# A change to a kernel

A Trainium2 kernel in raw Bass for eight cores. Each change is traced through the code before it is run; then its result is given, and at the end why.

## The inputs

From the reference program:

~~~python
D_MODEL = 1024
BATCH = 1
SEQ = 1024
DEPTH = 1
CHUNK = 64
EPS = 1e-6
SSM_HEADS = 16
SSM_HEAD_DIM = 64
SSM_WIDTH = SSM_HEADS * SSM_HEAD_DIM
SSM_GROUPS = 2
D_STATE = 128
SSM_CONV = 4
XBC_WIDTH = SSM_WIDTH + 2 * SSM_GROUPS * D_STATE
ATTN_HEADS = 16
KV_HEADS = 4
HEAD_DIM = 64
ATTN_WIDTH = ATTN_HEADS * HEAD_DIM
KV_WIDTH = KV_HEADS * HEAD_DIM
WINDOW = 128
WINDOW_CHUNKS = WINDOW // CHUNK
ROPE_DIMS = HEAD_DIM // 4
ROPE_THETA = 500000.0
MIX_WIDTH = SSM_WIDTH + ATTN_WIDTH
IN_WIDTH = SSM_WIDTH + XBC_WIDTH + SSM_HEADS + ATTN_WIDTH + 2 * KV_WIDTH
D_FF = 2816
FFN_CONV = 3
kernel_name = 'hymba_ssd_swa_sink_convglu_block'
_drawn_inputs = setup_inputs
def setup_inputs(seed: int = 0) -> dict:
    key = jax.random.key(seed)
    ks = jax.random.split(key, 20)
    f32 = jnp.float32
    x = jax.random.normal(ks[0], (BATCH, SEQ, D_MODEL), f32)
    offset = jax.random.randint(ks[1], (BATCH, 1), 0, 1024) * CHUNK
    positions = (offset + jnp.arange(SEQ)[None, :]).astype(jnp.int32)
    norm_mix = 1.0 + 0.02 * jax.random.normal(ks[2], (DEPTH, D_MODEL), f32)
    w_in = jax.random.normal(ks[3], (DEPTH, D_MODEL, IN_WIDTH), f32) * D_MODEL ** -0.5
    conv_w = jax.random.normal(ks[4], (DEPTH, SSM_CONV, XBC_WIDTH), f32) * SSM_CONV ** -0.5
    conv_b = 0.02 * jax.random.normal(ks[5], (DEPTH, XBC_WIDTH), f32)
    dt0 = jnp.exp(jax.random.uniform(ks[6], (DEPTH, SSM_HEADS), f32, np.log(1e-3), np.log(1e-1)))
    dt_bias = dt0 + jnp.log(-jnp.expm1(-dt0))
    a_log = jnp.log(jax.random.uniform(ks[7], (DEPTH, SSM_HEADS), f32, 1.0, 16.0))
    d_skip = 1.0 + 0.1 * jax.random.normal(ks[8], (DEPTH, SSM_HEADS), f32)
    ssm_norm = 1.0 + 0.02 * jax.random.normal(ks[9], (DEPTH, SSM_WIDTH), f32)
    q_norm = 1.0 + 0.02 * jax.random.normal(ks[10], (DEPTH, HEAD_DIM), f32)
    k_norm = 1.0 + 0.02 * jax.random.normal(ks[11], (DEPTH, HEAD_DIM), f32)
    sinks = 0.5 * jax.random.normal(ks[12], (DEPTH, ATTN_HEADS), f32)
    w_out = jax.random.normal(ks[13], (DEPTH, MIX_WIDTH, D_MODEL), f32) * MIX_WIDTH ** -0.5
    norm_ffn = 1.0 + 0.02 * jax.random.normal(ks[14], (DEPTH, D_MODEL), f32)
    w_ffn_in = jax.random.normal(ks[15], (DEPTH, D_MODEL, 2 * D_FF), f32) * D_MODEL ** -0.5
    ffn_conv_w = jax.random.normal(ks[16], (DEPTH, FFN_CONV, D_FF), f32) * FFN_CONV ** -0.5
    ffn_conv_b = 0.02 * jax.random.normal(ks[17], (DEPTH, D_FF), f32)
    w_ffn_out = jax.random.normal(ks[18], (DEPTH, D_FF, D_MODEL), f32) * D_FF ** -0.5
    return {'x': x, 'positions': positions, 'norm_mix': norm_mix, 'w_in': w_in,
            'conv_w': conv_w, 'conv_b': conv_b, 'dt_bias': dt_bias, 'a_log': a_log,
            'd_skip': d_skip, 'ssm_norm': ssm_norm, 'q_norm': q_norm, 'k_norm': k_norm,
            'sinks': sinks, 'w_out': w_out, 'norm_ffn': norm_ffn, 'w_ffn_in': w_ffn_in,
            'ffn_conv_w': ffn_conv_w, 'ffn_conv_b': ffn_conv_b, 'w_ffn_out': w_ffn_out}
def setup_inputs(seed=0):
    import zlib
    import numpy as np
    out = dict(_drawn_inputs(seed))
    spreads = {}
    factors = {'norm_mix': 2.829,
     'conv_b': 2.997,
     'ssm_norm': 4.523,
     'q_norm': 8.0,
     'k_norm': 8.0,
     'sinks': 8.0,
     'norm_ffn': 4.507,
     'ffn_conv_b': 6.382,
     'd_skip': 40.526}
    for name, (base, spread) in spreads.items():
        noise = np.random.default_rng([zlib.crc32(name.encode()), seed]).standard_normal(out[name].shape)
        drawn = base * np.exp(spread * noise) if base else spread * noise
        out[name] = __import__('jax').numpy.asarray(drawn.astype(out[name].dtype))
    for name, factor in factors.items():
        out[name] = (out[name] * factor).astype(out[name].dtype)
    return out
~~~

## The kernel

This version passes the check below. Parts that the changes do not touch are left out, as marked.

~~~python
from contextlib import ExitStack
import numpy as np
import concourse.bass as bass
from concourse import mybir
F32 = mybir.dt.float32
F32R = mybir.dt.float32r
I32 = mybir.dt.int32
ACT = mybir.ActivationFunctionType
ALU = mybir.AluOpType
AX = mybir.AxisListType
NCORES = 8
P = 128
L = 1024
D = 1024
NK = D // P
NT = L // P
EPS = 1e-6
PASSES = ("hi", 0), ("hi", 1), ("lo", 0)
SSM_H, SSM_P, SSM_G, STATE, SSM_CONV = 16, 64, 2, 128, 4
# ... lines 20 to 22 left out
ROPE = HD // 4
RH = ROPE // 2
# ... lines 25 to 29 left out
D_FF = 2816
NF = D_FF // P
FFN_CONV = 3
BIG = 1e30
OWN = L // NCORES
HALO = FFN_CONV - 1
NE = OWN + HALO
E0 = L - NE
KEY0 = L - 2 * P
NKEY = L - KEY0
QPAD = 8
NQ, QC0 = OWN + QPAD, L - OWN - QPAD
CC0 = E0 - 4
NC_ = L - CC0
NCH = 256
NCHUNK = L // NCH
# ... lines 46 to 59 stand in the diff
BLOCKS = [("B", g) for g in range(SSM_G)] + [("x", j) for j in range(NK)]
UNITS = WINDOWS + BLOCKS + [("attn", m) for m in range(NK)] + [("ssm", m) for m in range(NK)] + FFN_ORDER
# ... lines 62 to 68 stand in the diff
                  ("ffn_b", NF), ("gq", 1), ("gq_pair", 1), ("gk", 1), ("gk_pair", 1), ("dskip", NK), ("valid", NT), ("inv_freq", 1),
                  ("sink", 8), ("sink_halo", 1), ("dt_bias", SSM_H), ("a_log", SSM_H), ("key_mask", CHUNK)):
    VEC[_name] = slice(_n, _n + _w)
    _n += _w
NVEC = _n
CST, _n = {}, 0
for _name, _w in (("ident", P), ("ones", P), ("upto", P), ("after", P), ("pair", P), ("half", 2), ("cap6", NE), ("cap7", NE)):
    CST[_name] = slice(_n, _n + _w)
    _n += _w
NCST = _n
def slot(u):
# ... lines 80 to 85 stand in the diff
        self.eng, self.sem, self.n = eng, sem, 0
    def link(self, ins, meanwhile=lambda: None):
        ins.then_inc(self.sem, 1)
        self.n += 1
        meanwhile()
        self.eng.wait_ge(self.sem, self.n)
# ... lines 92 to 95 left out
def share(nc, ctx, *groups):
    size = lambda group: sum(-(-int(np.prod(shape[1:])) // 8) * 8 for _, shape, _ in group)
    most, out = max(size(g) for g in groups), {}
    for n, group in enumerate(groups):
        last = n == len(groups) - 1
        with ExitStack() as brief:
            stack = ctx if last else brief
            for name, shape, dt in group:
                out[name] = stack.enter_context(nc.sbuf_tensor(name, shape, dt))
            if last and size(group) < most:
                ctx.enter_context(nc.sbuf_tensor(f"rest_of_{group[0][0]}", [P, most - size(group)], F32))
    return out
def build():
# ... lines 109 to 116 left out
    w_d = dram_in("w", [NU, P, D])
    out_d = nc.dram_tensor("out", [OWN, D], F32, kind="ExternalOutput").ap()
    ctx = ExitStack()
    sb = lambda name, shape, dt=F32: ctx.enter_context(nc.sbuf_tensor(name, shape, dt))
    sem = lambda name: ctx.enter_context(nc.semaphore(name))
    vec, cst = sb("vec_sb", [P, NVEC]), sb("cst_sb", [P, NCST])
    wdt_raw, wdt = sb("wdt_raw", [P, NK, SSM_H]), sb("wdt", [P, NK, 2, SSM_H], F32R)
    raw = [sb(f"raw{n}", [P, D]) for n in range(EARLY_SLOTS)]
    w_hi = [sb(f"w_hi{n}", [P, D], F32R) for n in range(2)]
    w_lo = [sb(f"w_lo{n}", [P, D], F32R) for n in range(2)]
    rs_x = sb("rs_x", [P, L])
    own = share(nc, ctx, [("qT", [P, 8 * NQ], F32), ("kT", [P, 2, NKEY], F32), ("vt", [P, 3, KV_H * HD], F32)],
                [("rs_e0", [P, NE], F32), ("rs_e1", [P, NE], F32), ("x_ext_sb", [P, NK, NE], F32)])
    qT, kT, vt, xn = (own[n] for n in ("qT", "kT", "vt", "x_ext_sb"))
    rs_e = [own[f"rs_e{i}"] for i in range(2)]
    xd = [sb(f"xd{n}", [P, NE]) for n in range(2)]
    CT = sb("CT", [P, SSM_G, NE])
    zy = sb("zy", [P, 2, NK, NE])
    zr, yv = zy[:, 0], zy[:, 1]
    flat3 = lambda ap: ap[:, :, :, :].rearrange("p a b c -> p (a b c)")
    token_rs = sb("token_rs", [P, 1])
    eps, power = sb("eps", [P, 1]), sb("power", [P, 17])
    k_ms, k_rs, q_ms, q_rs = sb("k_ms", [P, 8]), sb("k_rs", [P, 8]), sb("q_ms", [P, 17]), sb("q_rs", [P, 17])
    nsink = sb("nsink", [P, 9])
    top, ntop, sink_arg, sink_exp, row_sum, inv = (sb(n, [P, 17]) for n in ("top", "ntop", "sink_arg", "sink_exp", "row_sum", "inv"))
    t1, t2, t3, t4 = (sb(f"dt_{n}", [P, NT, SSM_H]) for n in range(4))
    dt, dA, wx, ea = sb("dt_sb", [P, NT, SSM_H]), sb("dA", [P, NT, SSM_H]), sb("wx", [P, NT, SSM_H]), sb("ea", [P, SSM_H])
    nacs = sb("nacs", [P, 2, SSM_H])
    scan_size = 2 * NT * P + 2 * 4 * NE + 2 * 2 * NE
    late = share(nc, ctx, [("x_sb", [P, NCHUNK, NK, NCH], F32)],
# ... lines 147 to 154 left out
    xall, W, Ce, prob = ([late[f"{n}{i}"] for i in range(2)] for n in ("xall", "W", "Ce", "prob"))
    three = share(nc, ctx,
                  [("pre", [P, SSM_CONV - 1 + L], F32), ("conv", [P, 2, L], F32), ("bt", [P, PRE_T, SSM_G, STATE], F32),
                   ("cb", [P, SSM_G, 2, NE], F32), ("S", [P, SSM_W], F32), ("acsD0", [SSM_H, 2, NE], F32), ("acsD1", [SSM_H, 2, NE], F32),
# ... lines 159 to 176 stand in the diff
    ident, ones, upto, after, pair, half = (cst[:, CST[n]] for n in ("ident", "ones", "upto", "after", "pair", "half"))
    caps = [cst[:, CST["cap6"]], cst[:, CST["cap7"]]]
    one = lambda name, n=0: vec[:, VEC[name].start + n:VEC[name].start + n + 1]
    tap = lambda b, j: one("conv_w", b * SSM_CONV + j)
# ... lines 181 to 184 left out
    h_chunk = lambda i, part, ks: hT[:, ks, part, chunk_cols(i)] if i else hT_end[:, ks, part, :]
    h_full = x_sb[:, chunk(0)]
    k_half = [slice(0, NK // 2), slice(NK // 2, NK)]
    x_sums = [pu[:, i % 2, 0:NCH] for i in range(NCHUNK)]
    e_sums = pt[:, 0, 0:NE]
    rs_ps = pt[:, 1, 2 * P:3 * P]
    tiles = flat(pt[:, :, :]).rearrange("p (t c) -> p t c", c=P)
    marks = flat(pa[:, 2:, :]).rearrange("p (n c) -> p n c", c=P)
    heads_out = pa[:, 2, :]
    v_tiles = flat(pu[:, :, :]).rearrange("p (n c) -> p n c", c=P)
    k_sums_ps = pu[:, 1, NCH:NCH + 8]
    q_sums_ps = pu[:, 0, 8 * QPAD:8 * QPAD + 17]
    pair_bank = lambda p: pa[:, p % 4, :]
    decay_ps = pu[:, 1, 0:2 * NE]
# ... lines 199 to 206 left out
    pair_ps = [pu[:, 0, 0:8 * QPAD], pa[:, 2, :], pa[:, 3, :]]
    prob_of = [prob[1][:, 0:1, :], prob[0][:, :, :], prob[1][:, :, :]]
    marks_of = [marks[:, 0:1, :], marks, marks]
    vec_in, cst_in, pos_in, wdt_in, xe_in, out_stored = (sem(n) for n in ("vec_in", "cst_in", "pos_in", "wdt_in", "xe_in", "out_stored"))
    x_in = [sem(f"x_in{n}") for n in range(NCHUNK + 1)]
    raw_in = [sem(f"raw_in{n}") for n in range(SLOTS)]
    w_hi_done, w_lo_done, used, split_used, taken = (sem(n) for n in ("w_hi_done", "w_lo_done", "used", "split_used", "taken"))
    eps_set, x_squared, x_scaled, x_halved, x_summed, rms_done, rs_done, h_hi, h_lo = (
        sem(n) for n in ("eps_set", "x_squared", "x_scaled", "x_halved", "x_summed", "rms_done", "rs_done", "h_hi", "h_lo"))
    vector_step, pool_step = sem("vector_step"), sem("pool_step")
    angles, waved = sem("angles"), sem("waved")
    k_sq, k_perm, k_ss, k_ms_done, k_widened, k_rs_turned, k_cos, k_done = (
        sem(n) for n in ("k_sq", "k_perm", "k_ss", "k_ms_done", "k_widened", "k_rs_turned", "k_cos", "k_done"))
    q_sq, q_perm, q_ss, q_ms_done, q_rs_done, q_cos, q_done = (
        sem(n) for n in ("q_sq", "q_perm", "q_ss", "q_ms_done", "q_rs_done", "q_cos", "q_done"))
    v_turned, v_done, c_conv, c_silu = (sem(n) for n in ("v_turned", "v_done", "c_conv", "c_silu"))
    dtw_hi, dtw_lo, dt_mm, dt_copied, dt_turned, dt_abs, dt_exp, dt_one, dt_ln, dA_ready, sums, r_exp, acs_done = (
        sem(n) for n in ("dtw_hi", "dtw_lo", "dt_mm", "dt_copied", "dt_turned", "dt_abs", "dt_exp", "dt_one", "dt_ln", "dA_ready",
                         "sums", "r_exp", "acs_done"))
    s_mm, ntop_done, exp_done, prob_done, prob_turned, probT_done, pv_mm, aT_done = (
        sem(n) for n in ("s_mm", "ntop_done", "exp_done", "prob_done", "prob_turned", "probT_done", "pv_mm", "aT_done"))
    half_done, pre_done, conv_begun, conv_done, silu, turned_x, tile_read, cb_mm, st_mm, st_copied = (
        sem(n) for n in ("half_done", "pre_done", "conv_begun", "conv_done", "silu", "turned_x", "tile_read", "cb_mm", "st_mm", "st_copied"))
    spread_done, decay_mm, seg_done, w_exp, c_exp, W_done, Ce_done, xd_done, y_mm, y_done = (
        sem(n) for n in ("spread_done", "decay_mm", "seg_done", "w_exp", "c_exp", "W_done", "Ce_done", "xd_done", "y_mm", "y_done"))
    z_silu, gated, y_sq, e_added, e_summed, e_rms, e_rs_done, mixS_done = (
        sem(n) for n in ("z_silu", "gated", "y_sq", "e_added", "e_summed", "e_rms", "e_rs_done", "mixS_done"))
# ... lines 234 to 239 stand in the diff
        eng.wait_ge(used, USED[u])
    def wait_raw(eng, u):
        eng.wait_ge(raw_in[slot(u)], 16 * SLOT_COUNT[u])
    def x_dead(eng):
        eng.wait_ge(h_lo, 2 * NCHUNK)
        eng.wait_ge(x_squared, 2 * NCHUNK)
    with ctx, nc.Block() as block:
        @block.sync
        def _(sp):
            def unit(u):
                if BEFORE[u] in SPLIT and slot(u) >= EARLY_SLOTS and u < U_OUT + SLOTS:
                    sp.wait_ge(split_used, NB)
                elif BEFORE[u] in SPLIT:
                    sp.wait_ge(w_lo_done, SPLIT.index(BEFORE[u]) + 1)
                elif BEFORE[u] is not None:
                    wait_used(sp, BEFORE[u])
                sp.dma_start(raw[slot(u)][:, :], w_d[u]).then_inc(raw_in[slot(u)], 16)
# ... lines 257 to 275 left out
            for u in range(EARLY_SLOTS, NU):
# ... lines 277 to 279 left out
                sp.wait_ge((o_left, o_right)[n], 1)
                sp.dma_start(out_d[:, cols], o[:, cols]).then_inc(out_stored, 16)
            sp.wait_ge(out_stored, 32)
        @block.scalar
# ... lines 284 to 292 stand in the diff
                for h in range(2):
                    act.wait_ge(x_in[i + 1 if i else h], 16)
                    nc.scalar.activation(x_sq[i % 2][:, k_half[h]], x_sb[:, chunk(i), k_half[h]], ACT.Square).then_inc(x_squared, 1)
            def h_high(i):
                for h in range(2):
                    act.wait_ge(x_scaled, 2 * i + h + 1)
                    nc.scalar.activation(h_chunk(i, 0, k_half[h]), x_sb[:, chunk(i), k_half[h]], ACT.Copy).then_inc(h_hi, 1)
            def root(dst, sums_):
                return nc.scalar.activation(dst, sums_, ACT.Sqrt, bias=eps[:, :], scale=1.0 / D)
# ... lines 302 to 306 left out
            def gained(dst, src, gain, k, sem_):
                nc.scalar.activation(dst[:, k, :], src[:, k, :], ACT.Copy, scale=one(gain, k)).then_inc(sem_, 1)
            def token_root(n):
                act.wait_ge(e_summed, n + 1)
                root(rs_e[n][:, :], e_sums).then_inc(e_rms, 1)
            def exps(a):
                cs = stat_cols[a]
                act.wait_ge(ntop_done, a + 1)
                for n in range(cs.stop - cs.start):
                    c = slice(cs.start + n, cs.start + n + 1)
                    nc.scalar.activation(prob_of[a][:, n, :], marks_of[a][:, n, :], ACT.Exp, bias=ntop[:, c], scale=q_rs[:, c], accum_out=row_sum[:, c])
                nc.scalar.activation(sink_exp[:, cs], sink_arg[:, cs], ACT.Exp).then_inc(exp_done, 1)
            def copy_probT(a):
                act.wait_ge(prob_turned, a + 1)
                n = 1 if a == 0 else 8
                nc.scalar.activation(probT[:, 0:n, :], marks[:, 0:n, :], ACT.Copy).then_inc(probT_done, 1)
            def conv_begin(b):
# ... lines 324 to 330 left out
                nc.scalar.activation(conv[b % 2][:, :], pre[:, SSM_CONV - 1:], ACT.Identity, bias=one("conv_b", b),
                                     scale=tap(b, SSM_CONV - 1)).then_inc(conv_begun, 1)
# ... lines 333 to 343 left out
            def copy_cb(g):
                act.wait_ge(cb_mm, g + 1)
                nc.scalar.activation(cb[:, g], two(pt[:, 0, 0:2 * NE], NE), ACT.Copy).then_inc(st_copied, 1)
            def copy_state(j):
                act.wait_ge(st_mm, j + 1)
                nc.scalar.activation(S[:, j * P:(j + 1) * P], pt[:, 0, 0:STATE], ACT.Copy).then_inc(st_copied, 1)
            def conv_gate(f):
                act.wait_ge(gate_read, f + 1)
                if f >= 2:
                    act.wait_ge(hidf_done, f - 1)
                nc.scalar.activation(cv[f % 2][:, :], gate_sb[f % 2][:, HALO:], ACT.Identity, bias=one("ffn_b", f),
                                     scale=one("ffn_w", f * FFN_CONV + 2)).then_inc(cv_begun, 1)
            def silu_gate(f):
                act.wait_ge(cv_done, f + 1)
                nc.scalar.activation(cv[f % 2][:, :], cv[f % 2][:, :], ACT.Silu).then_inc(cv_silu, 1)
# ... lines 359 to 366 stand in the diff
            square_x(0)
            square_x(1)
            h_high(1)
            x_root(0)
# ... lines 371 to 378 left out
            nc.scalar.activation(wdt[:, :, 0, :], wdt_raw[:, :, :], ACT.Copy).then_inc(dtw_hi, 1)
# ... lines 380 to 383 left out
            split_hi(0)
            split_hi(1)
            for b in range(2 + NK):
# ... lines 387 to 395 left out
                if b == 1:
                    nc.scalar.activation(ea[:, :], vec[:, VEC["a_log"]], ACT.Exp)
                    act.wait_ge(dt_abs, 1)
                    nc.scalar.activation(t2[:, :, :], t2[:, :, :], ACT.Exp, scale=-1.0).then_inc(dt_exp, 1)
# ... lines 400 to 402 left out
                    nc.scalar.activation(vt[:, :, :], flat(pu[:, :, :])[:, 0:3 * KV_H * HD].rearrange("p (r c) -> p r c", r=3), ACT.Copy).then_inc(v_done, 1)
                if b == 3:
                    wait_used(act, UNIT["z", 7])
# ... lines 406 to 408 left out
                if b == 1:
                    act.wait_ge(sums, 1)
                    nc.scalar.activation(t4[:, 0:PRE_T, :], pt[:, 1, 0:PRE_T * SSM_H].rearrange("p (t h) -> p t h", h=SSM_H), ACT.Exp).then_inc(r_exp, 1)
# ... lines 412 to 414 left out
                if b + 2 < NB:
                    split_hi(b + 2)
# ... lines 417 to 426 left out
            for n, ks in enumerate((range(NK - 1), range(NK - 1, NK))):
# ... lines 428 to 432 left out
                nc.scalar.activation(zr[:, ks.start:ks.stop, :], yv[:, ks.start:ks.stop, :], ACT.Square).then_inc(y_sq, 1)
            split_hi(NB)
            token_root(0)
            for m in range(NK):
# ... lines 437 to 454 stand in the diff
            def inverse_root(dst, src, n):
                c.link(nc.gpsimd.tensor_tensor(dst, src, power[:, 0:n], ALU.pow))
            def add_squares(ks):
                for k in ks:
# ... lines 459 to 462 left out
            def spread_acs(j):
                if j >= 2:
                    pool.wait_ge(decay_mm, j - 1)
                nc.gpsimd.tensor_tensor(acsD[j % 2][:, :, :], over(acsT[:, :], 2), each(cst[0:SSM_H, 2 * j:2 * j + 2], NE), ALU.mult).then_inc(spread_done, 1)
# ... lines 467 to 472 left out
            def skip(j):
# ... lines 474 to 476 left out
                nc.gpsimd.tensor_scalar(xd[j % 2][:, :], conv[j % 2][:, E0:], one("dskip", j), None, ALU.mult).then_inc(xd_done, 1)
            c.link(nc.gpsimd.memset(power[:, :], -0.5))
            for b in range(2 + NK):
                if b == 1:
                    pool.wait_ge(waved, 1)
                    for dst, at, gain in ((k_wave, 0, "gk"), (q_wave, NKEY - NQ, "gq")):
                        nc.gpsimd.tensor_scalar(dst[:, 0], wave[:, 0, at:], one(gain + "_pair"), None, ALU.mult)
                        ins = nc.gpsimd.tensor_scalar(dst[:, 1], wave[:, 1, at:], one(gain), None, ALU.mult)
# ... lines 485 to 505 left out
            pool.dma_start(xn[:, :, :], xe_d).then_inc(xe_in, 16)
# ... lines 507 to 513 left out
                add_squares((m,))
            pool.wait_ge(xn_sq, NK)
            nc.gpsimd.tensor_tensor(zr[:, 0, :], zr[:, 0, :], zr[:, NK - 1, :], ALU.add).then_inc(e_added, 1)
        @block.vector
        def _(dve):
# ... lines 519 to 525 stand in the diff
                for h in range(2):
                    dve.wait_ge(x_squared, 2 * i + h + 1)
                    for k in range(4 * h, 4 * h + 4):
                        ins = nc.vector.tensor_scalar(x_sb[:, chunk(i), k], x_sb[:, chunk(i), k], one("g_mix", k), None, ALU.mult)
                    ins.then_inc(x_scaled, 1)
# ... lines 531 to 534 left out
            def h_low(i, place):
                for h in range(2):
                    dve.wait_ge(h_hi, 2 * place + h + 1)
                    nc.vector.tensor_tensor(h_chunk(i, 1, k_half[h]), x_sb[:, chunk(i), k_half[h]], h_chunk(i, 0, k_half[h]).bitcast(F32), ALU.subtract).then_inc(h_lo, 1)
# ... lines 539 to 578 left out
            def k_finish():
# ... lines 580 to 584 left out
                nc.vector.tensor_tensor(kT[:, :, :], kT[:, :, :], two(pu[:, 0, :], NKEY), ALU.mult).then_inc(k_done, 1)
# ... lines 586 to 646 left out
            def decay_sums():
# ... lines 648 to 651 left out
                nc.vector.tensor_copy(acsT[:, :], pt[0:SSM_H, 1, at:at + NE]).then_inc(acs_done, 1)
                nc.vector.tensor_copy(wx[:, PRE_T:, :], dt[:, PRE_T:, :])
                c.link(nc.vector.tensor_tensor(wx[:, 0:PRE_T, :], t4[:, 0:PRE_T, :], dt[:, 0:PRE_T, :], ALU.mult))
            def take_half(b, n):
                if n:
                    dve.wait_ge(split_used, b + 1)
# ... lines 658 to 662 left out
                nc.vector.tensor_tensor(pre[:, SSM_CONV - 1 + cols.start:SSM_CONV - 1 + cols.stop], pa[:, n, :], rs_x[:, cols], ALU.mult).then_inc(pre_done, 1)
# ... lines 664 to 670 left out
            def read_b(g):
                dve.wait_ge(turned_x, g + 1)
                dve.wait_ge(k_cos, 1)
                nc.vector.tensor_copy(bt[:, :, g, :], tiles[:, 0:PRE_T, :]).then_inc(tile_read, 1)
# ... lines 675 to 694 left out
            def mix_weights(j):
# ... lines 696 to 698 left out
                nc.vector.tensor_tensor(W[j % 2][:, :, :, :], W[j % 2][:, :, :, :], cb[:, g].unsqueeze(2).to_broadcast([P, 2, 2, NE]), ALU.mult).then_inc(W_done, 1)
            def y_add(j):
                dve.wait_ge(y_mm, j + 1)
                dve.wait_ge(xd_done, j + 1)
                nc.vector.tensor_tensor(yv[:, j, :], pu[:, 0, 0:NE], xd[j % 2][:, :], ALU.add).then_inc(y_done, 1)
            def invert_token_rms(n):
                dve.wait_ge(e_rms, n + 1)
# ... lines 706 to 709 left out
            def attn_add(m):
# ... lines 711 to 713 left out
                nc.vector.tensor_tensor(xn[:, m, :], pa[:, m % 4, 0:NE], xn[:, m, :], ALU.add).then_inc(attn_added, 1)
            def ssm_add(m):
                wait_used(dve, UNIT["ssm", m])
                c.link(nc.vector.tensor_tensor(ssm_part[m % 2][:, :], pa[:, m % 4, 0:NE], rs_e[0][:, :], ALU.mult))
                nc.vector.tensor_tensor(xn[:, m, :], ssm_part[m % 2][:, :], xn[:, m, :], ALU.add).then_inc(xn_done, 1)
            def read_gate(f):
                wait_used(dve, UNIT["gate", f])
                if f >= 2:
                    dve.wait_ge(cv_begun, f - 1)
                nc.vector.tensor_tensor(gate_sb[f % 2][:, :], pa[:, f % 2, 0:NE], rs_e[1][:, :], ALU.mult).then_inc(gate_read, 1)
            def convolve_gate(f):
                dve.wait_ge(cv_begun, f + 1)
                for j in (1, 0):
                    ins = nc.vector.scalar_tensor_tensor(cv[f % 2][:, :], gate_sb[f % 2][:, j:j + OWN], one("ffn_w", f * FFN_CONV + j), cv[f % 2][:, :],
                                                         ALU.mult, ALU.add)
                    if j:
# ... lines 730 to 738 stand in the diff
            nc.vector.memset(eps[:, :], EPS).then_inc(eps_set, 1)
            scale_x(0)
            halve_x(0)
            scale_x(1)
# ... lines 743 to 763 left out
            nc.vector.memset(pre[:, 0:SSM_CONV - 1], 0.0)
            dve.wait_ge(dtw_hi, 1)
            nc.vector.tensor_tensor(wdt[:, :, 1, :], wdt_raw[:, :, :], wdt[:, :, 0, :].bitcast(F32), ALU.subtract).then_inc(dtw_lo, 1)
# ... lines 767 to 770 left out
            split_lo(0)
# ... lines 772 to 774 left out
            nc.vector.tensor_tensor(dtT, flat(pt[0:2 * SSM_H, :, :]), rs_x[0:2 * SSM_H, :], ALU.mult).then_inc(dt_copied, 1)
            for b in range(2 + NK):
# ... lines 777 to 816 left out
                if b + 2 < NB:
                    split_lo(b + 2)
# ... lines 819 to 831 left out
            y_add(7)
            dve.wait_ge(y_done, 8)
            gate_y(range(NK - 1, NK))
            split_lo(NB)
# ... lines 836 to 854 stand in the diff
            mm, turn = nc.tensor.matmul, nc.tensor.transpose
            def project(u, ps, tokens, ready=None):
                s = slot(u)
                wait_raw(pe, u)
                for k in range(NK):
                    if ready is not None:
                        pe.wait_ge(ready, k + 1)
                    ins = mm(ps, raw[s][:, k * P:(k + 1) * P], tokens(k), start=k == 0, stop=k == NK - 1)
                ins.then_inc(used, 1)
            def windows(p):
# ... lines 865 to 869 left out
                for u in (2 * p, 2 * p + 1):
                    project(u, pair_bank(p)[:, u % 2 * n:(u % 2 + 1) * n], lambda k: h_full[:, k, c0 - KEY0:c0 - KEY0 + n])
            def sum_x(i):
# ... lines 873 to 877 left out
                for k in range(2):
                    ins = mm(x_sums[i], ones, x_sq[i % 2][:, k], start=k == 0, stop=k == 1)
                ins.then_inc(x_summed, 1)
            def turn_v():
# ... lines 882 to 884 left out
                for r in range(3):
                    for m in range(2):
                        ins = turn(v_tiles[:, 2 * r + m, :], vraw[:, m, r * CHUNK:r * CHUNK + P], ident)
# ... lines 888 to 896 left out
            def k_pairs():
                pe.wait_ge(v_done, 1)
                mm(pu[:, 1, :], pair, flat(kraw[:, :, :]), start=True, stop=True).then_inc(k_perm, 1)
# ... lines 900 to 906 left out
            def q_pairs(a):
                pe.wait_ge(taken, NPAIR)
                pe.wait_ge(k_done, 1)
                mm(pair_ps[a], pair, qraw[:, part_cols(a)], start=True, stop=True).then_inc(q_perm, 1)
# ... lines 911 to 974 left out
            def sum_decays():
# ... lines 976 to 987 left out
                mm(ps[0:SSM_H, n + P:n + 2 * P], cols(PRE_T, PRE_T + 1), ones, start=False, stop=True).then_inc(sums, 1)
            def block_half(b, n):
                weights = {"hi": w_hi[b % 2], "lo": w_lo[b % 2]}
                if n == 0:
                    pe.wait_ge(w_hi_done, b + 1)
# ... lines 993 to 996 left out
                for wt, part_ in PASSES:
                    if wt == "lo" and n == 0:
                        pe.wait_ge(w_lo_done, b + 1)
# ... lines 1000 to 1004 left out
                ins.then_inc(split_used if n else half_done, 1)
# ... lines 1006 to 1029 left out
            def repeat_decays(j):
# ... lines 1031 to 1036 left out
                mm(decay_ps, cst[0:SSM_H, CST["ones"]], flat(acsD[j % 2][:, :, :]), start=True, stop=True).then_inc(decay_mm, 1)
            def scan_out(j):
# ... lines 1039 to 1045 left out
                for h in range(2):
                    rows = slice(h * SSM_P, (h + 1) * SSM_P)
                    ps = pu[rows, 0, 0:NE]
                    mm(ps, xall[j % 2][:, PRE_T, rows], W[j % 2][:, 0, h], start=True, stop=False)
                    mm(ps, xall[j % 2][:, PRE_T + 1, rows], W[j % 2][:, 1, h], start=False, stop=False)
                    ins = mm(ps, S[:, j * P + h * SSM_P:j * P + (h + 1) * SSM_P], Ce[j % 2][:, h], start=False, stop=True)
                ins.then_inc(y_mm, 1)
            def sum_tokens(n):
                pe.wait_ge(e_added, n + 1)
                mm(e_sums, ones, zr[:, 0, :], start=True, stop=True).then_inc(e_summed, 1)
            def attn_out(m):
                if m < 4:
                    pe.wait_ge(aT_done, 3)
                    pe.wait_ge(pre_done, 2 * NB)
                else:
                    pe.wait_ge(attn_added, m - 3)
                project(U_OUT + m, pa[:, m % 4, 0:NE], lambda k: aT[:, k, :])
            def ssm_out(m):
                if m < 4:
                    pe.wait_ge(attn_added, m + 5)
                else:
                    pe.wait_ge(xn_done, m - 3)
                project(UNIT["ssm", m], pa[:, m % 4, 0:NE], lambda k: mixS[:, k, :], None if m else mixS_done)
            def turn_token_rs():
                pe.wait_ge(e_rs_done, 2)
                turn(rs_ps, rs_e[1][:, HALO:], ident).then_inc(rs_turned, 1)
            def turn_xn(m):
                pe.wait_ge(xn_done, m + 1)
                turn(pu[:, m // 4, (m % 4) * P:(m % 4 + 1) * P], xn[:, m, HALO:], ident).then_inc(xn_turned, 1)
            def gate(f):
                if f >= 2:
                    pe.wait_ge(gate_read, f - 1)
# ... lines 1078 to 1099 stand in the diff
            windows(0)
            sum_x(0)
            windows(1)
            windows(2)
# ... lines 1104 to 1160 left out
            scan_out(7)
            for m in range(NK):
                ssm_out(m)
                if m == 0:
# ... lines 1165 to 1180 stand in the diff
    cst = np.zeros((P, NCST), np.float32)
    r = np.arange(P)
    cst[:, CST["ident"]] = np.eye(P)
    cst[:, CST["ones"]] = 1.0
# ... lines 1185 to 1187 left out
    first, second = r[d < RH], r[(d >= RH) & (d < ROPE)]
    cst[first + RH, CST["pair"].start + first] = -1.0
    cst[second - RH, CST["pair"].start + second] = 1.0
    cst[r, CST["half"].start + r // HD] = 1.0
    for t, name in enumerate(("cap6", "cap7")):
        cst[:, CST[name]] = np.where(KEY0 + t * P + r[:, None] <= E0 + np.arange(NE)[None, :], BIG, -BIG)
    return cst
def kernel(x, positions, norm_mix, w_in, conv_w, conv_b, dt_bias, a_log, d_skip, ssm_norm, q_norm, k_norm, sinks, w_out,
           norm_ffn, w_ffn_in, ffn_conv_w, ffn_conv_b, w_ffn_out):
    from concourse.bass_utils import run_bass_kernel_spmd
    arr = lambda a: np.asarray(a)
    w_in, w_out, w_ffn_in, w_ffn_out = (arr(a)[0] for a in (w_in, w_out, w_ffn_in, w_ffn_out))
# ... lines 1200 to 1203 left out
    def by_rows(a):
        return a.reshape(NK, P, P).transpose(1, 0, 2).reshape(P, D)
    units = []
    for kind, n in UNITS:
        cols = slice(n * P, (n + 1) * P)
        if kind == "q":
            units.append(by_rows(w_in[:, Q0 + head_cols[cols]]))
        elif kind in first_col:
            units.append(by_rows(w_in[:, first_col[kind] + n * P:first_col[kind] + (n + 1) * P]))
        elif kind == "attn":
            units.append(by_rows(w_out[SSM_W + head_cols][:, cols]))
        elif kind == "ssm":
            units.append(by_rows(w_out[:SSM_W, cols]))
        elif kind == "down":
            units.append(w_ffn_out[cols])
# ... lines 1219 to 1225 stand in the diff
    by_part = lambda a: arr(a)[0].reshape(-1, P).T
    vec[:, VEC["g_mix"]], vec[:, VEC["g_ffn"]], vec[:, VEC["g_ssm"]] = by_part(norm_mix), by_part(norm_ffn), by_part(ssm_norm)
    blocks = [8, 9, 0, 1, 2, 3, 4, 5, 6, 7, 10, 11]
    cw, cb = arr(conv_w)[0].reshape(SSM_CONV, NBX, P), arr(conv_b)[0].reshape(NBX, P)
    for n, b in enumerate(blocks):
        vec[:, VEC["conv_w"].start + n * SSM_CONV:VEC["conv_w"].start + (n + 1) * SSM_CONV] = cw[:, b].T
        vec[:, VEC["conv_b"].start + n] = cb[b]
    vec[:, VEC["ffn_w"]] = arr(ffn_conv_w)[0].reshape(FFN_CONV, NF, P).transpose(2, 1, 0).reshape(P, NF * FFN_CONV)
# ... lines 1234 to 1238 left out
    vec[:, VEC["dskip"]] = np.repeat(arr(d_skip)[0].reshape(NK, 2), SSM_P, axis=1).T
# ... lines 1240 to 1249 left out
    padded = np.concatenate([np.zeros((L - OWN, D), x.dtype), x])
    pos_padded = np.concatenate([np.zeros(L - OWN, positions.dtype), positions])
    in_maps = []
    for core in range(NCORES):
        xw = padded[core * OWN:core * OWN + L]
        own_vec = vec.copy()
        token = core * OWN - (L - OWN) + np.arange(L)
        own_vec[:, VEC["valid"]] = (token >= 0).astype(np.float32).reshape(NT, P).T
# ... lines 1258 to 1265 left out
~~~

## The check

Each version is built for the chip and then run in the instruction-level simulator with its race detector on. The run must end, and the outputs must be finite and agree with the reference within bounds. A version can fail by a data race, a semaphore race, a deadlock, NaN or inf, wrong values, a read of memory that it has not written, or a refusal by the build. The simulator fills memory that was never written with NaN and refuses most reads of bytes that still belong to an earlier tile. The race detector takes semaphore waits and drains, with what follows from them, as order. Queue order serves between TensorE's matmuls and transposes, except in the row-tile case below; on another engine it does not order a compute instruction's write after an earlier compute instruction's read, whatever the distance. It also counts as data races, when nothing orders them, two engines on one PSUM bank and 32-partition quadrant, reads included; two matmuls from different row tiles of one tiling mode into one bank and quadrant; and two Pool instructions in which different Q7 cores both read or both write the same 16 partitions, the cores being counted from each operand's start partition. A wait on an engine's compute instruction covers its earlier compute instructions. Most reads of SBUF or PSUM bytes last written under another tensor's name are refused, padding included.

## Change 1, to the kernel above

~~~diff
--- before.py
+++ after.py
@@ -46,14 +46,18 @@
 PRE_T = KEY0 // P
 NBX = 2 * SSM_G + NK
 EARLY_SLOTS = 8
-SLOTS = 20
-DOWN_LAG = 1
-FFN_ORDER = []
-for _f in range(NF + DOWN_LAG):
+SLOTS = 18
+GROUP = 4
+NG = -(-NF // GROUP)
+WIDTH = [min(GROUP, NF - g * GROUP) * P for g in range(NG)]
+VALUES = [(g, i) for g in range(NG) for i in range(WIDTH[g] // P)]
+FFN_ORDER = [("gate", 0)] + [("value", i) for i in range(GROUP + 1)]
+for _f in range(1, NF + 1):
     if _f < NF:
-        FFN_ORDER += [("gate", _f), ("value", _f)]
-    if _f >= DOWN_LAG:
-        FFN_ORDER += [("down", _f - DOWN_LAG)]
+        FFN_ORDER.append(("gate", _f))
+    if _f + GROUP < NF:
+        FFN_ORDER.append(("value", _f + GROUP))
+    FFN_ORDER.append(("down", _f - 1))
 WINDOWS = [("k", 0), ("k", 1), ("v", 0), ("v", 1), ("C", 0), ("C", 1)] + [("q", n) for n in range(8)] + [("z", n) for n in range(8)]
 COLUMNS = {"k": (KEY0, NKEY), "v": (KEY0, NKEY), "C": (CC0, NC_), "q": (QC0, NQ), "z": (E0, NE)}
 NPAIR = len(WINDOWS) // 2
@@ -62,7 +66,11 @@
 UNIT = {name: n for n, name in enumerate(UNITS)}
 NU = len(UNITS)
 U_OUT = UNIT["attn", 0]
-SPLIT = [UNIT[name] for name in BLOCKS] + [UNIT["down", f] for f in range(NF)]
+SPLIT = [UNIT[name] for name in BLOCKS] + [UNIT[name] for name in FFN_ORDER if name[0] != "gate"]
+SPLIT_NO = {UNITS[u]: n for n, u in enumerate(SPLIT)}
+NBUF = 3
+def buf(n):
+    return n % 2 if n < NB else (n - NB) % NBUF
 NB = len(BLOCKS)
 VEC, _n = {}, 0
 for _name, _w in (("g_mix", NK), ("g_ffn", NK), ("g_ssm", NK), ("conv_w", NBX * SSM_CONV), ("conv_b", NBX), ("ffn_w", NF * FFN_CONV),
@@ -80,6 +88,7 @@
     return u % EARLY_SLOTS if u < U_OUT else (u - U_OUT) % SLOTS
 SLOT_COUNT = [sum(slot(v) == slot(u) for v in range(u + 1)) for u in range(NU)]
 BEFORE = [max((v for v in range(u) if slot(v) == slot(u)), default=SPLIT[NB - 1] if u >= U_OUT else None) for u in range(NU)]
+PRIOR = [max((m for m in range(n) if buf(m) == buf(n)), default=NB - 1 if n >= NB else None) for n in range(len(SPLIT))]
 USED = [sum(v not in SPLIT for v in range(u + 1)) for u in range(NU)]
 class Chain:
     def __init__(self, eng, sem):
@@ -159,18 +168,21 @@
                    ("acsT", [SSM_H, NE], F32)],
                   [("h2", [P, NK, NE], F32), ("gate0", [P, NE], F32), ("gate1", [P, NE], F32), ("ssm_part0", [P, NE], F32),
                    ("ssm_part1", [P, NE], F32), ("cv0", [P, OWN], F32), ("cv1", [P, OWN], F32), ("hidf0", [P, OWN], F32), ("hidf1", [P, OWN], F32)]
-                  + [(f"hid{n}", [P, 2, OWN], F32R) for n in range(2)] + [("o", [P, D], F32)])
-    pre, bt, cb, S, acsT, h2, o = (three[n] for n in ("pre", "bt", "cb", "S", "acsT", "h2", "o"))
+                  + [(f"hid{n}", [P, 2, OWN], F32R) for n in range(2)] + [("o", [P, D], F32), ("h2s", [P, NK, 2, OWN], F32R)]
+                  + [(f"vsb{n}", [P, GROUP * P], F32) for n in range(2)])
+    pre, bt, cb, S, acsT, h2, o, h2s = (three[n] for n in ("pre", "bt", "cb", "S", "acsT", "h2", "o", "h2s"))
     conv = [three["conv"][:, n, :] for n in range(2)]
-    acsD, gate_sb, ssm_part, cv, hidf, hid = ([three[f"{n}{i}"] for i in range(2)] for n in ("acsD", "gate", "ssm_part", "cv", "hidf", "hid"))
+    acsD, gate_sb, ssm_part, cv, hidf, hid, vsb = ([three[f"{n}{i}"] for i in range(2)]
+                                                   for n in ("acsD", "gate", "ssm_part", "cv", "hidf", "hid", "vsb"))
     before_b = bt[:, :, :, :].rearrange("p t g n -> p (t g n)")
     kraw, vraw = (before_b[:, n * 2 * NKEY:(n + 1) * 2 * NKEY].rearrange("p (m t) -> p m t", m=2) for n in range(2))
     posi, dtT = S[:, 0:NKEY].bitcast(I32), conv[1][0:2 * SSM_H, :]
     x_sq = [sq.rearrange("p (k t) -> p k t", k=NK) for sq in (flat3(zy)[:, 0:NK * NCH], three["conv"][:, :, :].rearrange("p a b -> p (a b)"))]
     k_wave, q_wave = turns, rest[:, :, 0:NQ]
-    first = share(nc, ctx, [("hT", [P, NK, 2, KEY0], F32R)], [(f"raw{s}", [P, D], F32) for s in range(EARLY_SLOTS, SLOTS)])
+    first = share(nc, ctx, [("hT", [P, NK, 2, KEY0], F32R)], [(f"raw{s}", [P, D], F32) for s in range(EARLY_SLOTS, SLOTS)] + [("w_hi2", [P, D], F32R), ("w_lo2", [P, D], F32R)])
     end = share(nc, ctx, [("hT_end", [P, NK, 2, NKEY], F32R)], [("mixS", [P, NK, NE], F32), ("xnT", [P, D], F32)])
     hT, hT_end, mixS, xnT = first["hT"], end["hT_end"], end["mixS"], end["xnT"]
+    w_hi, w_lo = w_hi + [first["w_hi2"]], w_lo + [first["w_lo2"]]
     raw = raw + [first[f"raw{s}"] for s in range(EARLY_SLOTS, SLOTS)]
     psum = lambda name, banks: ctx.enter_context(nc.psum_tensor(name, [P, banks, 512], F32))
     pa, pt, pu = psum("ps_proj", 4), psum("ps_turn", 2), psum("ps_attn", 2)
@@ -234,6 +246,7 @@
     attn_added, xn_done, xn_sq, h2_done, xn_turned, xnT_done = (
         sem(n) for n in ("attn_added", "xn_done", "xn_sq", "h2_done", "xn_turned", "xnT_done"))
     rs_turned, token_rs_done = sem("rs_turned"), sem("token_rs_done")
+    h2_hi, h2_lo, value_copied, value_turned = (sem(n) for n in ("h2_hi", "h2_lo", "value_copied", "value_turned"))
     gate_read, cv_begun, cv_done, cv_silu, hidf_done, hid_hi, hid_lo, left_made, o_left, o_right = (
         sem(n) for n in ("gate_read", "cv_begun", "cv_done", "cv_silu", "hidf_done", "hid_hi", "hid_lo", "left_made", "o_left", "o_right"))
     def wait_used(eng, u):
@@ -284,9 +297,9 @@
         def _(act):
             def split_hi(n):
                 wait_raw(act, SPLIT[n])
-                if n >= 2:
-                    act.wait_ge(split_used, n - 1)
-                nc.scalar.activation(w_hi[n % 2][:, :], raw[slot(SPLIT[n])][:, :], ACT.Copy).then_inc(w_hi_done, 1)
+                if PRIOR[n] is not None:
+                    act.wait_ge(split_used, PRIOR[n] + 1)
+                nc.scalar.activation(w_hi[buf(n)][:, :], raw[slot(SPLIT[n])][:, :], ACT.Copy).then_inc(w_hi_done, 1)
             def square_x(i):
                 if i >= 2:
                     act.wait_ge(x_summed, i - 1)
@@ -359,8 +372,15 @@
             def hidden_high(f):
                 act.wait_ge(hidf_done, f + 1)
                 if f >= 2:
-                    act.wait_ge(split_used, NB + f - 1)
+                    act.wait_ge(split_used, SPLIT_NO["down", f - 2] + 1)
                 nc.scalar.activation(hid[f % 2][:, 0], hidf[f % 2][:, :], ACT.Copy).then_inc(hid_hi, 1)
+            def h2_high(m):
+                nc.scalar.activation(h2s[:, m, 0, :], xn[:, m, HALO:], ACT.Copy, scale=one("g_ffn", m)).then_inc(h2_hi, 1)
+            def copy_value(g):
+                act.wait_ge(split_used, SPLIT_NO["value", max(v for v in range(NF) if VALUES[v][0] == g)] + 1)
+                if g >= 2:
+                    act.wait_ge(value_turned, g - 1)
+                nc.scalar.activation(vsb[g % 2][:, 0:WIDTH[g]], pa[:, 2 + g % 2, 0:WIDTH[g]], ACT.Copy).then_inc(value_copied, 1)
             def copy_xnT(h):
                 act.wait_ge(xn_turned, NK)
                 nc.scalar.activation(xnT[:, h * 512:(h + 1) * 512], pu[:, h, :], ACT.Copy).then_inc(xnT_done, 1)
@@ -437,18 +457,30 @@
                 act.wait_ge(xn_done, m + 1)
                 gained(h2, xn, "g_ffn", m, h2_done)
                 nc.scalar.activation(zr[:, m, :], xn[:, m, :], ACT.Square).then_inc(xn_sq, 1)
+                h2_high(m)
+                if m in (1, 3):
+                    split_hi(NB + (m + 1) // 2)
             token_root(1)
             copy_xnT(0)
             copy_xnT(1)
+            for n in range(3, GROUP + 1):
+                split_hi(NB + n)
+                if n == 3:
+                    conv_gate(0)
+            copy_value(0)
             for f in range(NF):
-                conv_gate(f)
+                if f and f % GROUP == 0:
+                    copy_value(f // GROUP)
+                if f:
+                    conv_gate(f)
                 if f == 2:
                     act.wait_ge(rs_turned, 1)
                     nc.scalar.activation(token_rs[:, :], rs_ps[:, 0:1], ACT.Copy).then_inc(token_rs_done, 1)
                 silu_gate(f)
                 hidden_high(f)
-                if f + 1 < NF:
-                    split_hi(NB + f + 1)
+                if f + 1 + GROUP < NF:
+                    split_hi(SPLIT_NO["value", f + 1 + GROUP])
+                split_hi(SPLIT_NO["down", f])
         @block.gpsimd
         def _(pool):
             c = Chain(pool, pool_step)
@@ -519,7 +551,7 @@
             c = Chain(dve, vector_step)
             def split_lo(n):
                 dve.wait_ge(w_hi_done, n + 1)
-                nc.vector.tensor_tensor(w_lo[n % 2][:, :], raw[slot(SPLIT[n])][:, :], w_hi[n % 2][:, :].bitcast(F32), ALU.subtract).then_inc(w_lo_done, 1)
+                nc.vector.tensor_tensor(w_lo[buf(n)][:, :], raw[slot(SPLIT[n])][:, :], w_hi[buf(n)][:, :].bitcast(F32), ALU.subtract).then_inc(w_lo_done, 1)
             def scale_x(i):
                 if not i:
                     dve.wait_ge(vec_in, 16)
@@ -730,9 +762,13 @@
                         c.link(ins)
                 ins.then_inc(cv_done, 1)
             def hidden(f):
+                g, i = f // GROUP, f % GROUP
                 dve.wait_ge(cv_silu, f + 1)
-                wait_used(dve, UNIT["value", f])
-                nc.vector.tensor_tensor(hidf[f % 2][:, :], cv[f % 2][:, :], pa[:, 2 + f % 2, 0:OWN], ALU.mult).then_inc(hidf_done, 1)
+                dve.wait_ge(value_turned, g + 1)
+                nc.vector.tensor_tensor(hidf[f % 2][:, :], cv[f % 2][:, :], pt[:, g % 2, i * P:(i + 1) * P], ALU.mult).then_inc(hidf_done, 1)
+            def h2_low(m):
+                dve.wait_ge(h2_hi, m + 1)
+                nc.vector.tensor_tensor(h2s[:, m, 1, :], h2[:, m, HALO:], h2s[:, m, 0, :].bitcast(F32), ALU.subtract).then_inc(h2_lo, 1)
             def hidden_low(f):
                 dve.wait_ge(hid_hi, f + 1)
                 nc.vector.tensor_tensor(hid[f % 2][:, 1], hidf[f % 2][:, :], hid[f % 2][:, 0].bitcast(F32), ALU.subtract).then_inc(hid_lo, 1)
@@ -836,19 +872,31 @@
             invert_token_rms(0)
             for m in range(NK):
                 ssm_add(m)
+                if m:
+                    h2_low(m - 1)
+                if m in (2, 4):
+                    split_lo(NB + m // 2)
+            h2_low(NK - 1)
             invert_token_rms(1)
+            read_gate(0)
+            for n in range(3, GROUP + 1):
+                split_lo(NB + n)
+                if n == 3:
+                    convolve_gate(0)
             for f in range(NF):
-                read_gate(f)
-                convolve_gate(f)
+                if f:
+                    read_gate(f)
+                    convolve_gate(f)
                 hidden(f)
                 hidden_low(f)
-                if f + 1 < NF:
-                    split_lo(NB + f + 1)
+                if f + 1 + GROUP < NF:
+                    split_lo(SPLIT_NO["value", f + 1 + GROUP])
+                split_lo(SPLIT_NO["down", f])
             dve.wait_ge(token_rs_done, 1)
             dve.wait_ge(xnT_done, 2)
             for n, (made, done) in enumerate(((left_made, o_left), (split_used, o_right))):
                 cols = slice(n * 512, (n + 1) * 512)
-                dve.wait_ge(made, NB + NF if n else 1)
+                dve.wait_ge(made, len(SPLIT) if n else 1)
                 nc.vector.scalar_tensor_tensor(o[:, cols], pu[:, n, :], token_rs[:, :], xnT[:, cols], ALU.mult, ALU.add).then_inc(done, 1)
         @block.tensor
         def _(pe):
@@ -1078,22 +1126,48 @@
                 else:
                     pe.wait_ge(xn_done, 5 + f)
                 project(UNIT["gate", f], pa[:, f % 2, 0:NE], lambda k: h2[:, k, :], None if f else h2_done)
-            def value(f):
-                if f >= 2:
-                    pe.wait_ge(hidf_done, f - 1)
+            def value(v):
+                g, i = VALUES[v]
+                n, width = SPLIT_NO["value", v], WIDTH[g]
+                per = D // width
+                if i == 0:
+                    pe.wait_ge(xn_done, NK)
+                    if g >= 2:
+                        pe.wait_ge(value_copied, g - 1)
+                pe.wait_ge(w_hi_done, n + 1)
+                for wt, part_ in PASSES:
+                    if wt == "lo":
+                        pe.wait_ge(w_lo_done, n + 1)
+                    w = {"hi": w_hi, "lo": w_lo}[wt][buf(n)]
+                    for j in range(per):
+                        k = i * per + j
+                        if g == 0:
+                            pe.wait_ge((h2_hi, h2_lo)[part_], k + 1)
+                        ins = mm(pa[:, 2 + g % 2, 0:width], h2s[:, k, part_, :], w[:, j * width:(j + 1) * width],
+                                 start=i == 0 and wt == "hi" and part_ == 0 and j == 0, stop=k == NK - 1 and wt == "lo")
+                ins.then_inc(split_used, 1)
+            def turn_value(g):
+                pe.wait_ge(value_copied, g + 1)
+                if g == 0:
+                    pe.wait_ge(e_rms, 2)
+                elif g == 1:
+                    pe.wait_ge(token_rs_done, 1)
                 else:
-                    pe.wait_ge(xn_done, 7 + f)
-                project(UNIT["value", f], pa[:, 2 + f % 2, 0:OWN], lambda k: h2[:, k, HALO:])
+                    pe.wait_ge(hidf_done, GROUP * (g - 1))
+                for i in range(WIDTH[g] // P):
+                    ins = turn(pt[:, g % 2, i * P:(i + 1) * P], vsb[g % 2][:, i * P:(i + 1) * P], ident)
+                ins.then_inc(value_turned, 1)
             def down(f):
-                pe.wait_ge(w_lo_done, NB + f + 1)
+                n_ = SPLIT_NO["down", f]
+                pe.wait_ge(w_lo_done, n_ + 1)
                 pe.wait_ge(hid_lo, f + 1)
                 if f == 0:
                     pe.wait_ge(xnT_done, 2)
-                last, n_ = f == NF - 1, (NB + f) % 2
+                last = f == NF - 1
                 parts = [(n, o_) for n in range(3) for o_ in range(2)]
                 for n, o_ in sorted(parts, key=lambda part_: part_[1]) if last else parts:
                     tok, w = ((0, w_hi), (0, w_lo), (1, w_hi))[n]
-                    ins = mm(pu[:, o_, :], hid[f % 2][:, tok], w[n_][:, o_ * 512:(o_ + 1) * 512], start=f == 0 and n == 0, stop=last and n == 2)
+                    ins = mm(pu[:, o_, :], hid[f % 2][:, tok], w[buf(n_)][:, o_ * 512:(o_ + 1) * 512], start=f == 0 and n == 0, stop=last and n == 2)
                     if last and n == 2 and o_ == 0:
                         ins.then_inc(left_made, 1)
                 ins.then_inc(split_used, 1)
@@ -1165,16 +1239,22 @@
                     sum_tokens(0)
             for m in range(7):
                 turn_xn(m)
+            gate(0)
+            turn_xn(7)
+            sum_tokens(1)
+            for v in range(GROUP + 1):
+                value(v)
             for f in range(NF):
-                gate(f)
-                if f == 0:
-                    turn_xn(7)
-                    sum_tokens(1)
-                value(f)
+                if f:
+                    gate(f)
                 if f == 1:
                     turn_token_rs()
-                if f >= DOWN_LAG:
-                    down(f - DOWN_LAG)
+                if f % GROUP == 0:
+                    turn_value(f // GROUP)
+                if f and f + GROUP < NF:
+                    value(f + GROUP)
+                if f:
+                    down(f - 1)
             down(NF - 1)
     return nc
 def constants():
@@ -1219,7 +1299,10 @@
         elif kind == "gate":
             units.append(by_rows(w_ffn_in[:, cols]))
         else:
-            units.append(by_rows(w_ffn_in[:, D_FF + n * P:D_FF + (n + 1) * P]))
+            g, i = VALUES[n]
+            per = D // WIDTH[g]
+            tile = w_ffn_in[i * per * P:(i + 1) * per * P, D_FF + g * GROUP * P:D_FF + g * GROUP * P + WIDTH[g]]
+            units.append(tile.reshape(per, P, WIDTH[g]).transpose(1, 0, 2).reshape(P, D))
     w = np.ascontiguousarray(np.stack(units))
     w_dt = np.ascontiguousarray(w_in[:, DT0:DT0 + SSM_H].reshape(NK, P, SSM_H).transpose(1, 0, 2))
     vec = np.zeros((P, NVEC), np.float32)
~~~

### Trace

1. The diff, in order.
 - Constants: `SLOTS` 20 to 18, `GROUP = 4`, NG = 6, WIDTH = five of 512 and one of 256. `FFN_ORDER` becomes gate0, value0..4, then gate f, value f+4, down f-1.
 - `SPLIT` gains the values; `SPLIT_NO`, `buf` and `PRIOR` are new.
 - Sharing: `h2s`, `vsb0/1` join `three`; `w_hi2/w_lo2` join `first`.
 - Semaphores: `h2_hi, h2_lo, value_copied, value_turned`.
 - Scalar: `split_hi` on PRIOR, `hidden_high`, `h2_high`, `copy_value`, new loop order.
 - Vector: `split_lo`, `hidden` from `pt`, `h2_low`, new order, final wait `len(SPLIT)`.
 - Tensor: `value` with tokens as output rows, `turn_value`, `down` on `buf(n_)`, new order.
 - Host: value tiles repacked.

2. Space. `hT` is 8*2*768 = 12288 words. The new list is 10 slots plus 2 buffers of 1024 = 12288, equal. In `three`, the first group is 1032+2048+1536+520+1024+528+136 = 6824 words. The second is 1040 + 4*136 + 4*128 + 2*256 + 1024 + 2048 + 1024 = 6704. It fits, with a 120-word rest, so nothing grows.

3. Numbering. NB = 10, U_OUT = 32, gate0 = unit 48, value0 = 49. SPLIT numbers: value0..4 = 10..14, value5 = 15, down0 = 16, ..., value21 = 47, down16 = 48, down17..21 = 49..53. Scalar splits 10; 11 and 12 at m = 1, 3; 13, 14; then value f+5 and down f per trip. Vector takes the same order, and Tensor consumes values 0..4, then value f+4, down f-1. All three rise by one, so the counting waits match. Total 54 = `len(SPLIT)`.

4. Split buffers. PRIOR[10] = 8, [11] = 9, [12] = default 9, [13] = 10, [15] = 12, [16] = 13, [53] = 50. Is `w_hi2` written while `hT` is still read? `act.wait_ge(split_used, PRIOR[n] + 1)` gives 10, the last block's matmul, and covers earlier Tensor work. Vector writes `w_lo2` after `w_hi_done`, so it follows. Vector's read of the old `w_hi` is covered because both `value` and `down` wait `w_lo_done` before raising `split_used`.

5. Raw slots. Units 32..39 follow 24..31 by `w_lo_done`. Units 40..49 wait `split_used` 10. Unit 50 (value1, slot 0) waits for attn0. Unit 67 (slot 17) has BEFORE = 49; `u < U_OUT + SLOTS` is false, so it waits `w_lo_done` 11. `USED` excludes values and `value` no longer increments `used`, so the count agrees.

6. New bytes over old names. `h2s` is at words 3632..5680, over `bt`, `cb` and part of `S`; `vsb` is at 5680..6704, over `S`, `acsD` and `acsT`. `h2_high(0)` follows `xn_done` 1, which follows the Tensor work of ssm 0, issued after `scan_out(7)`, the last reader of `S`. `mix_weights(7)` reads `cb` on Vector before `ssm_add(0)`. Pool's decay spreading feeds `decay_mm`, before that matmul. The old readers are finished.

7. The split of h2. Scalar writes `h2`, then `h2s` high from the same product; `h2_low(m)` waits `h2_hi` m+1, which covers `gained(m)` too. `value` for g = 0 waits per k up to 8; later values come behind it. The products are hi*hi, hi*lo, lo*hi. Output is at most 512 fp32 columns, one bank.

8. Accumulation flags. Group 0: value0 uses k 0, 1 and starts once with j == 0 in the first pass; value3 ends with k = 7 in the lo pass. Group 5: per = 4, value20 has k 0..3, value21 has 4..7. Does an interleaved group clear the bits? Gates use `pa` banks 0, 1, downs use `pu`, and value4 uses bank 3, so bank 2 keeps its bits.
 The host tile puts row (i*per+j)*128+p at column j*width+c, as the matmul reads it; group 5 reads columns 2560..2815 of the value half.

9. Banks 2 and 3 of `pa`. Before value0, `xn_done` 8 finishes `ssm_add` reads. value8 (g = 2) waits `value_copied` 1, value20 (g = 5) waits 4, both the copy of group g-2. `copy_value(0)` waits `split_used` 14, `copy_value(5)` waits 48 (value21). No two engines meet there: Vector then reads only banks 0 and 1.

10. `pt`. `turn_value(0)` writes bank 0 after `e_rms` 2, Scalar's second read of `e_sums`. `turn_value(1)` writes bank 1 after `token_rs_done` 1. Could `turn_value(2)` hit bank 0 during `hidden(3)`? It waits `hidf_done` 4; group 5 waits 16, past hidden(15). `hidden` waits `value_turned` g+1 and reads column block i, whose rows are feature block 4g+i and columns tokens, matching `cv`. `token_rs` is read in bank 1 while Vector uses bank 0.

11. `vsb`. Group 2 waits `value_turned` 1, group 5 waits 4. Group 5's transposes read only the 256 columns written. All is fp32 with the fp32 identity.

12. Same-engine rewrites. `hidden(f)` lost `wait_used`; does its write of `hidf[f % 2]` still follow `hidden_low(f-2)`'s read? `cv_silu` f+1 follows `cv_done` f+1 from `convolve_gate(f)`, later on Vector than that read. Scalar's read in `hidden_high(f-2)` precedes `silu_gate(f)` on the same queue, so `cv_silu` covers it as well. `hid[f % 2]` is guarded by down f-2.

13. Deadlock, first trips. Scalar splits 13 after value0, `conv_gate(0)` needs `gate_read` 1, and Vector reads gate 0 before `split_lo(13)`. Scalar splits 14 after value1. Vector does `convolve_gate(0)` then `split_lo(14)`. value2 needs split 12, value3 split 13, value4 split 14; all arrive. `copy_value(0)` needs value3 only. f = 0: turn, hidden, splits 15 and 16, needing `split_used` 13 and 14. Tensor at f = 1 then does gate 1, value5, down0.

14. Middle: Scalar at f = 3 splits 21 after down1 and 22 after value7 (number 19, Tensor f = 3), whose low half Vector made at f = 2. f = 4: `copy_value(1)` needs value7, already issued; `turn_value(1)` follows, then value8. `token_rs_done` comes at Scalar f = 2, from `turn_token_rs` at f = 1.

15. Last: f = 16 splits 47 after down14 and 48 after value20, which needs split 45 from f = 15 and copy 4 from f = 12. f = 20 copies group 5, complete at Tensor f = 17. Split 53 waits for down18, issued at Tensor f = 19. No cycle. The loads run in unit order with a lag of 18 units, wider than the consumers' spread.

16. Before the loop, `h2_low(m-1)` waits for Scalar work that needs only `xn_done` m. `split_lo(11)` at m = 2 needs Scalar's m = 1. `split_hi(11)` needs unit 50, loaded after attn0. `copy_xnT` needs `turn_xn(7)`, issued straight after gate(0). It closes.

17. Left-out lines (277 to 279, the Pool tail, `invert_token_rms`) are not judged. The riskiest new accesses are the first write of `w_hi2` over `hT`, closed by `split_used` 10, and `turn_value` into a `pt` bank under Vector's reads, closed by `pe.wait_ge(hidf_done, GROUP * (g - 1))`. No fault was found on the printed lines; the forecast is a pass.

Verdict before the run: it passes the check (chance of passing: 88 in 100).

### Result

The version passed the check. It also gave the right result on a Trainium2 chip.

## Why change 1 passed

A near version deadlocked:

~~~text
DeadlockException: Deadlock detected!
simulate(): machine quiescent with 5 timeline(s) still parked — deadlock:
  Core 0: PE waits for DVE, DVE waits for ACT, ACT waits for PE.
  Core 0: PE is stuck at I-3583 (EventSemaphore, just before kernel.py:1118): xn_done (Sem218) is 5 and must be >= 6. DVE I-1584 (TensorTensor, kernel.py:746) would add 1, but comes 5 instructions after I-1579, where DVE is stuck; 2 more instructions would add to it.
[cut]
~~~

From that version to this one (the hunks that bear on the fault; 5 others are left out):

~~~diff
--- before.py
+++ after.py
@@ -69,5 +69,7 @@
 SPLIT = [UNIT[name] for name in BLOCKS] + [UNIT[name] for name in FFN_ORDER if name[0] != "gate"]
 SPLIT_NO = {UNITS[u]: n for n, u in enumerate(SPLIT)}
-NBUF = 2
+NBUF = 3
+def buf(n):
+    return n % 2 if n < NB else (n - NB) % NBUF
 NB = len(BLOCKS)
 VEC, _n = {}, 0
@@ -87,4 +89,5 @@
 SLOT_COUNT = [sum(slot(v) == slot(u) for v in range(u + 1)) for u in range(NU)]
 BEFORE = [max((v for v in range(u) if slot(v) == slot(u)), default=SPLIT[NB - 1] if u >= U_OUT else None) for u in range(NU)]
+PRIOR = [max((m for m in range(n) if buf(m) == buf(n)), default=NB - 1 if n >= NB else None) for n in range(len(SPLIT))]
 USED = [sum(v not in SPLIT for v in range(u + 1)) for u in range(NU)]
 class Chain:
@@ -177,7 +180,8 @@
     x_sq = [sq.rearrange("p (k t) -> p k t", k=NK) for sq in (flat3(zy)[:, 0:NK * NCH], three["conv"][:, :, :].rearrange("p a b -> p (a b)"))]
     k_wave, q_wave = turns, rest[:, :, 0:NQ]
-    first = share(nc, ctx, [("hT", [P, NK, 2, KEY0], F32R)], [(f"raw{s}", [P, D], F32) for s in range(EARLY_SLOTS, SLOTS)])
+    first = share(nc, ctx, [("hT", [P, NK, 2, KEY0], F32R)], [(f"raw{s}", [P, D], F32) for s in range(EARLY_SLOTS, SLOTS)] + [("w_hi2", [P, D], F32R), ("w_lo2", [P, D], F32R)])
     end = share(nc, ctx, [("hT_end", [P, NK, 2, NKEY], F32R)], [("mixS", [P, NK, NE], F32), ("xnT", [P, D], F32)])
     hT, hT_end, mixS, xnT = first["hT"], end["hT_end"], end["mixS"], end["xnT"]
+    w_hi, w_lo = w_hi + [first["w_hi2"]], w_lo + [first["w_lo2"]]
     raw = raw + [first[f"raw{s}"] for s in range(EARLY_SLOTS, SLOTS)]
     psum = lambda name, banks: ctx.enter_context(nc.psum_tensor(name, [P, banks, 512], F32))
@@ -294,7 +298,7 @@
             def split_hi(n):
                 wait_raw(act, SPLIT[n])
-                if n >= NBUF:
-                    act.wait_ge(split_used, n - NBUF + 1)
-                nc.scalar.activation(w_hi[n % NBUF][:, :], raw[slot(SPLIT[n])][:, :], ACT.Copy).then_inc(w_hi_done, 1)
+                if PRIOR[n] is not None:
+                    act.wait_ge(split_used, PRIOR[n] + 1)
+                nc.scalar.activation(w_hi[buf(n)][:, :], raw[slot(SPLIT[n])][:, :], ACT.Copy).then_inc(w_hi_done, 1)
             def square_x(i):
                 if i >= 2:
~~~

The easiest place to break is progress, inside the loop in which Vector still runs `ssm_add`. Scalar calls `split_hi(12)` at m = 3, and Vector calls `split_lo(12)` at m = 4, before `ssm_add(5)`. Tensor issues value 0 only after `turn_xn(7)`, so split 12 must not need it.

In this version `buf(12)` is 2 and `PRIOR[12]` is 9. The line `act.wait_ge(split_used, PRIOR[n] + 1)` therefore asks for 10, the last block, which is done by then. That count also covers the old `hT` bytes under `w_hi2`.

With `NBUF = 2` the wait was `act.wait_ge(split_used, n - NBUF + 1)`, so 11, which is value 0 itself. The message prints the cycle: PE waits for DVE, DVE for ACT, ACT for PE. PE has `xn_done` 5 and needs 6, which fits `turn_xn(5)`. DVE's next increment comes five instructions further on, and two more follow, which fits `ssm_add(5)` to `ssm_add(7)`. The part of the message shown does not print the DVE and ACT waits; by the code they are likely `w_hi_done` 13 and `split_used` 11. The wait in `split_lo(12)` stands exactly five instructions before the `xn_done` increment of `ssm_add(5)`.

The deciding rule comes from the code: a wait placed ahead of work on a queue may not need a result that itself depends on that work.

The trace in hindsight. The forecast was right. Step 4 decided it, with "[12] = default 9" and a wait of 10, but it used them only against overwriting `hT`.

Step 16 is false in "needs only xn_done m". `split_hi(11)` and `split_hi(12)` stand ahead of later `h2_high` calls on Scalar, so `h2_low(2)` onward also needs unit 50 loaded and `split_used` 10, and `h2_low(4)` onward also needs unit 51. The step followed split 11 and left out split 12, the one that hung the near version.

The other counts hold when recounted. Step 17 set aside left-out lines, and step 15's load lag was asserted rather than run by hand; the pass settles both for the simulated run.

To carry over. When weight splits are moved ahead of their matmuls into a loop that still feeds the Tensor queue, compute for each early split which `split_used` count frees its buffer, and check that Tensor reaches that count without anything queued behind the split.
